# A change to a kernel

A Trainium2 kernel in Tile. Each change is traced through the code before it is run; then its result is given, and at the end why.

## The inputs

From the reference program:

~~~python
D_MODEL = 2048
BATCH = 1
SEQ = 256
DEPTH = 1
DEC_BATCH = 8
DEC_SEQ = 1
PAST_LEN = 2048
PAGE_SIZE = 128
D_MIX = D_MODEL
D_A = D_MIX // 2
D_B = D_MIX - D_A
H_A = 4
DK = D_A // H_A
DV = D_A // H_A
G_B = 8
CONV_W = 3
D_FF = 5504
CHUNK = 64
GATE_CAP = 15.0
EPS = 1e-6
D_IN_TOT = 4 * D_A + 2 * H_A + 3 * D_B
kernel_name = "hymba_mlstm_shortconv_macaron_step"
_drawn_inputs = setup_inputs
def setup_inputs(seed: int = 0) -> dict:
    key = jax.random.key(seed)
    ks = iter(jax.random.split(key, 32))
    f32 = jnp.float32
    def nrm(shape, scale):
        return jax.random.normal(next(ks), shape, f32) * scale
    def gain(shape):
        return 1.0 + nrm(shape, 0.05)
    b_in = jax.random.normal(next(ks), (DEPTH, H_A), f32) * 0.1
    b_fg = 3.0 + jax.random.normal(next(ks), (DEPTH, H_A), f32) * 0.1
    return {
        "x_prompt": nrm((BATCH, SEQ, D_MODEL), 1.0),
        "x_sample": nrm((DEC_BATCH, DEC_SEQ, D_MODEL), 1.0),
        "state_mlstm_C": nrm((DEPTH, DEC_BATCH, H_A, DK, DV), 0.1),
        "state_mlstm_n": nrm((DEPTH, DEC_BATCH, H_A, DK), 0.1),
        "state_mlstm_m": nrm((DEPTH, DEC_BATCH, H_A), 1.0),
        "state_conv": nrm((DEPTH, DEC_BATCH, CONV_W - 1, D_B), 1.0),
        "norm_ffn1": gain((DEPTH, D_MODEL)),
        "ffn1_gate": nrm((DEPTH, D_MODEL, D_FF), D_MODEL ** -0.5),
        "ffn1_up": nrm((DEPTH, D_MODEL, D_FF), D_MODEL ** -0.5),
        "ffn1_down": nrm((DEPTH, D_FF, D_MODEL), D_FF ** -0.5),
        "norm_mix": gain((DEPTH, D_MODEL)),
        "w_in": nrm((DEPTH, D_MODEL, D_IN_TOT), D_MODEL ** -0.5),
        "b_gates": jnp.concatenate([b_in, b_fg], axis=-1),
        "conv_w": nrm((DEPTH, CONV_W, D_B), CONV_W ** -0.5),
        "conv_b": nrm((DEPTH, D_B), 0.02),
        "norm_mlstm": gain((DEPTH, D_A)),
        "norm_conv": gain((DEPTH, D_B)),
        "w_out": nrm((DEPTH, D_MIX, D_MODEL), D_MIX ** -0.5),
        "norm_ffn2": gain((DEPTH, D_MODEL)),
        "ffn2_gate": nrm((DEPTH, D_MODEL, D_FF), D_MODEL ** -0.5),
        "ffn2_up": nrm((DEPTH, D_MODEL, D_FF), D_MODEL ** -0.5),
        "ffn2_down": nrm((DEPTH, D_FF, D_MODEL), D_FF ** -0.5),
        "norm_final": gain((D_MODEL,)),
    }
def setup_inputs(seed=0):
    import zlib
    import numpy as np
    out = dict(_drawn_inputs(seed))
    spreads = {}
    factors = {'conv_b': 4.82, 'norm_mlstm': 3.775, 'norm_ffn2': 3.65}
    for name, (base, spread) in spreads.items():
        noise = np.random.default_rng([zlib.crc32(name.encode()), seed]).standard_normal(out[name].shape)
        drawn = base * np.exp(spread * noise) if base else spread * noise
        out[name] = __import__('jax').numpy.asarray(drawn.astype(out[name].dtype))
    for name, factor in factors.items():
        out[name] = (out[name] * factor).astype(out[name].dtype)
    return out
~~~

## The kernel

This version passes the check below. Parts that the changes do not touch are left out, as marked.

~~~python
from contextlib import ExitStack
import concourse.bass as bass
import concourse.tile as tile
from concourse import mybir
from concourse.masks import make_identity
from concourse._compat import with_exitstack
# ... lines 7 to 12 stand in the diff
KB = D // 128
SEQ = 256
NS = 8
T = SEQ + NS
DFF = 5504
NFB = DFF // 128
HALVES = (range(0, 22), range(22, NFB))
DA = 1024
# ... lines 21 to 24 left out
WK = 8
WARM = 29
SW, SX, S3 = 2.0**14, 2.0**8, 2.0**8
SA = {"1": 2.0**9, "2": 2.0**7}
SEEN = 16
SUMS = (2.0**20, 2.0**60)
SQUARES = (2.0, 2.0**29)
NSTAT = 320
SPANS = [slice(128, T), slice(0, 128)]
# ... lines 34 to 41 stand in the diff
V_ML, V_NC, V_CB, V_CW = 64, 72, 80, 88
NV = 112
Q, K, V, O, GB, GC, XC = (8 * i for i in range(7))
def head_blocks(hd):
    return [p + 2 * hd + i for p in (Q, K, V) for i in range(2)]
def conv_blocks(cb):
    return [GC + cb, XC + cb, GB + cb]
MIX_ORDER = "h0 c0 h1 c1 c2 h2 c3 c4 h3 c5 c6 c7 o0 o1 o2 o3 o4 o5 o6 o7".split()
# ... lines 50 to 72 stand in the diff
    ffn("1", 2)
    add("gates", a["wg"], KB, 64)
    for item in MIX_ORDER:
        for b in mix_blocks(item):
            add(("in", b), a["win"][b], KB)
    half = KB // 2
    for k0 in (0, half):
        for db in range(2):
            add(("out", db), a["wout"][db][:, k0 : k0 + half], half)
    for db in range(2, KB):
        add(("out", db), a["wout"][db], KB)
    ffn("2", 0)
    return plan
def hymba_step(tc: tile.TileContext, a: dict):
    nc = tc.nc
    with tc.tile_pool(name="shared", bufs=1) as pool:
# ... lines 89 to 102 left out
def step(ctx: ExitStack, tc: tile.TileContext, a: dict, shared, bad=None):
# ... lines 104 to 106 left out
    half_size = bad is not None
    PART = F16 if half_size else F32R
    sw, sx, s3 = (SW, SX, S3) if half_size else (1.0, 1.0, 1.0)
    sa = SA if half_size else {"1": 1.0, "2": 1.0}
    AHEAD = 5 if half_size else 2
    queue = nc.gpsimd if half_size else nc.sync
    side = nc.gpsimd if half_size else nc.vector
    const = ctx.enter_context(tc.tile_pool(name="const", bufs=1))
    hpool = ctx.enter_context(tc.tile_pool(name="hpool", bufs=1))
    xpool = ctx.enter_context(tc.tile_pool(name="xpool", bufs=1))
    wpool = ctx.enter_context(tc.tile_pool(name="wpool", bufs=3))
    tmp = ctx.enter_context(tc.tile_pool(name="tmp", bufs=2))
    psum = ctx.enter_context(tc.tile_pool(name="psum", bufs=4, space=PSUM))
    vecs = const.tile([128, NV], F32, name="vecs")
    h = []
    hpair, hfour = [], []
    for kb in range(0, KB, 4):
# ... lines 124 to 140 left out
    if half_size:
        for _ in range(WARM):
            idle = psum.tile([128, 512], F32, tag="ps", name="idle", bufs=8)
            nc.tensor.matmul(idle[:, :128], ones16, ones16, start=True, stop=True)
    zeros = const.tile([128, SEQ], F32, name="zeros")
    nc.vector.memset(zeros, 0.0)
    rs, eps = {}, {}
    for n, g in ((D, 1.0 / (sw * sx)), (D, 1.0), (HD, 1.0), (128, 1.0)):
        rs[n, g] = s = (g / (2.0 * n)) ** (1.0 / 3.0)
        eps[n, g] = const.tile([128, 1], F32, name=f"eps{n}_{g}")
        nc.vector.memset(eps[n, g], EPS / (s * s))
    gains = vecs
    if half_size:
        gains = const.tile([128, V_FIN], F32, name="gains")
    if half_size:
        make_identity(nc, ident)
        nc.gpsimd.memset(beyond, 1.0)
        nc.gpsimd.affine_select(
# ... lines 159 to 165 stand in the diff
            nc.scalar.activation(dst, src, AF.Copy, scale=scale)
        else:
            nc.scalar.copy(dst, src)
    def low(dst, src, hi, scale=1.0):
        hi = hi if half_size else hi.bitcast(F32)
        if half_size or not isinstance(scale, float):
            nc.vector.scalar_tensor_tensor(
                dst, src, scale, hi, op0=ALU.mult, op1=ALU.subtract
            )
        else:
            nc.vector.tensor_tensor(dst, src, hi, op=ALU.subtract)
    def fetch():
        if not plan:
            return
        key, src, n, m, several = plan.pop(0)
# ... lines 181 to 188 stand in the diff
        lows = []
        for src, (h_, l_), cols in pairs:
            h_, l_ = h_[:, :n, cols], l_[:, :n, cols]
            src = src[:, :, : cols.stop - cols.start]
# ... lines 193 to 208 stand in the diff
    def tick(step=None):
        if step is None:
            seq[0] = int(seq[0]) + 1
        else:
            seq[0] += step
        for fn, args in agenda.pop(seq[0], []):
            fn(*args)
    def bank():
        return psum.tile([128, 512], F32, tag="ps", name="ps", bufs=8)
    def three(ps, wh, wl, xk, first, last):
        nc.tensor.matmul(ps, wh, xk[:, 0, :], start=first, stop=False)
        nc.tensor.matmul(ps, wh, xk[:, 1, :], start=False, stop=False)
        nc.tensor.matmul(ps, wl, xk[:, 0, :], start=False, stop=last)
    def product(key, x, order, m=128):
        tick()
        ps = bank()[:m, :T]
        k, half = 0, 0.5
        while k < len(order):
            while plan and len(ready) + len(held) < AHEAD:
                fetch()
            got, hi, lo, n = ready.pop(0)
            assert got == key, (got, key)
            for i in range(n):
                three(
                    ps, hi[:, i, :m], lo[:, i, :m], x[order[k]], k == 0, k == len(order) - 1
                )
# ... lines 235 to 325 stand in the diff
        for k0 in range(0, KB, WK):
            while plan and len(ready) + len(held) < AHEAD:
                fetch()
            got, hi, lo, n = ready.pop(0)
            assert got == key and n == WK, (got, key, n)
            for k in range(0, n, 4):
                for term, (w, part) in enumerate(((hi, 0), (hi, 1), (lo, 0))):
                    for c in range(4):
                        nc.tensor.matmul(
                            ps[32 * c : 32 * c + 32], w[:, k + c, :32],
                            x[k0 + k + c][:, part, :], start=(k0 + k + term == 0),
                            stop=(k0 + k + 4 == KB and term == 2), tile_position=(0, 32 * c),
                        )
            if k0 + n < KB:
                fetch()
        return ps
    def products2(keys, x, order):
        ps = [bank()[:, :T] for _ in keys]
        k = 0
        while k < len(order):
            tick()
            for j, key in enumerate(keys):
                while plan and len(ready) + len(held) < AHEAD:
                    fetch()
                got, hi, lo, n = ready.pop(0)
# ... lines 351 to 361 left out
    def products_by_span(keys, x, order, spans):
# ... lines 363 to 366 left out
        held = {key: [] for key in keys}
        for _ in range(len(ready) + len(plan)):
            if not ready:
                fetch()
            tile_ = ready.pop(0)
# ... lines 372 to 388 left out
    def products4(x, ahead):
        ps = [bank()[:, :T] for _ in range(4)]
        ahead(FIRST[0])
        fetch()
        for g, (k0, nk, j0, nj) in enumerate(FIRST):
# ... lines 394 to 399 left out
            _, hi, lo, _ = ready.pop(0)
            for n, (w, part) in enumerate(((hi, 0), (hi, 1), (lo, 0))):
                for k in range(nk):
                    for j in range(nj):
                        nc.tensor.matmul(
                            ps[j0 + j], w[:, nk * j + k, :], x[k0 + k][:, part, :],
                            start=(k0 + k + n == 0), stop=(k0 + k == KB - 1 and n == 2),
                        )
        return ps
    def t264(tag, bufs=2, p=128):
        return tmp.tile([p, T], F32, tag=tag, name=tag, bufs=bufs)
    def split(dst, src, scale):
        high(dst[:, 0, :], src, scale)
        low(dst[:, 1, :], src, dst[:, 0, :], scale)
    stat = squares = None
    stats, norms, verdicts = [], [], []
    if half_size:
        stat = const.tile([128, NSTAT], F32, name="stat")
        nc.gpsimd.memset(stat, 2.0 * SUMS[0])
# ... lines 419 to 424 stand in the diff
            stats.append(j)
            for r in rows or [slice(0, 128)]:
                nc.vector.tensor_reduce(
                    stat[r, j : j + 1], ps[r, n - SEEN : n], axis=mybir.AxisListType.X,
                    op=ALU.add, apply_absolute_value=True,
                )
    def watch_norm(ssum):
        if half_size:
            j = 2 * len(norms)
            norms.append(j)
            for i, op in enumerate((ALU.min, ALU.add)):
# ... lines 436 to 441 stand in the diff
        ok = tmp.tile([128, 3, n], F32, tag="okp", name="okp", bufs=1)
        nc.vector.scalar_tensor_tensor(
            ok[:, 0], one, PAIR_RATIO, other, op0=ALU.mult, op1=ALU.is_ge
        )
        nc.vector.scalar_tensor_tensor(
            ok[:, 1], other, PAIR_RATIO, one, op0=ALU.mult, op1=ALU.is_ge
        )
        nc.vector.memset(ok[:, 2], 1.0)
# ... lines 450 to 455 stand in the diff
        verdicts.append(all_ok)
    def judge(x, bounds):
        n = x.shape[-1]
        ok = tmp.tile([128, NSTAT], F32, tag="ok", name="ok", bufs=1)[:, :n]
        nc.vector.tensor_scalar(ok, x, bounds[0], None, op0=ALU.is_ge)
        nc.vector.scalar_tensor_tensor(
            ok, x, bounds[1], ok, op0=ALU.is_le, op1=ALU.mult
        )
        all_ok = const.tile([128, 1], F32, name=f"verdict{len(verdicts)}")
        nc.vector.tensor_reduce(all_ok, ok, axis=mybir.AxisListType.X, op=ALU.min)
        verdicts.append(all_ok)
    def rsqrt(out, ssum, n, g=1.0, later=False):
        s = rs[n, g]
        w = ssum.shape[-1]
        narrow = w <= NS
        def part(tag):
            if narrow:
                return tmp.tile([128, NS], F32, tag=tag + "8", name=tag + "8", bufs=2)
# ... lines 474 to 493 left out
        ps = bank()[:, : src[0].shape[-1]]
# ... lines 495 to 497 left out
    class Norm:
        def __init__(self, tag, col):
            self.tag, self.col, self.x, self.acc = tag, col, [None] * KB, None
            self.forms = []
        def block(self, kb):
            self.cut(kb)
            self.square(kb)
        def cut(self, kb):
            x = xpool.tile([128, 2, T], PART, tag=f"x{kb}", name=f"x{self.tag}{kb}")
            gain = gains[:, self.col + kb : self.col + kb + 1]
            if half_size and self.col == V_N1 and kb == 0:
                nc.vector.tensor_scalar(
                    x[:, 0, :], h[0], vecs[:, self.col : self.col + 1], sx, op0=ALU.mult,
                    op1=ALU.mult,
                )
                nc.vector.tensor_scalar_mul(gains, vecs[:, :V_FIN], sx)
                low(x[:, 1, :], h[0], x[:, 0, :], gain)
            else:
                split(x, h[kb], gain)
# ... lines 517 to 539 stand in the diff
            side.tensor_tensor(sq, h[kb], h[kb], op=ALU.mult)
            if new:
                self.acc = sq
            else:
                side.tensor_tensor(self.acc, self.acc, sq, op=ALU.add)
        def square_pairs(self, pool, pairs):
            for i in pairs:
                sq = pool.tile([128, 2, T], F32, tag=f"f{i}", name=f"sq{i}")
                nc.scalar.activation(sq, hpair[i], AF.Square)
                if i == 0:
                    self.acc = sq
                elif half_size and i == 4:
                    self.more = sq
                elif half_size and i == 5:
                    side.tensor_tensor(self.more, self.more, sq, op=ALU.add)
                else:
                    nc.vector.tensor_tensor(self.acc, self.acc, sq, op=ALU.add)
                if half_size and i == KB // 2 - 1:
                    nc.vector.tensor_tensor(self.acc, self.acc, self.more, op=ALU.add)
        def finish_span(self, cols, *rest):
            self.ssum = column_sums(self.acc[:, cols], *rest)
            newton = rsqrt(self.r[:, cols], self.ssum, D, later=True)
            if half_size:
                j = len(stats)
                stats.append(j)
                nc.scalar.activation(
                    t264("ta")[:, : cols.stop - cols.start], self.ssum, AF.Copy, scale=2.0**10,
# ... lines 567 to 569 left out
        def finish(self, *rest):
            self.r = t264("rstd", 1)
            if len(self.acc.shape) == 3:
                rest += (self.acc[:, 1],)
                self.acc = self.acc[:, 0]
            self.ssum = column_sums(self.acc, *rest)
            rsqrt(self.r, self.ssum, D, 1.0 / (sw * sx))
            at(2, watch_norm, self.ssum)
    def ffn(layer, norm, done, start=None, end=None):
        with ExitStack() as stack:
            apool = stack.enter_context(tc.tile_pool(name=f"act_{norm.tag}", bufs=1))
            norm.fpool = fpool = stack.enter_context(
# ... lines 582 to 619 stand in the diff
                    nc.scalar.activation(sg, z[:, 0], AF.Silu)
# ... lines 621 to 639 stand in the diff
                    if first:
                        norm.finish()
                        first = False
                    zg = t264("ta")
                    nc.vector.tensor_tensor(zg, pg, norm.r, op=ALU.mult)
                    watch(pg)
                    sg = t264("tb")
                    nc.scalar.activation(sg, zg, AF.Silu)
                    pu = gate_up(j, "u")
                    zu = t264("tc")
# ... lines 650 to 662 stand in the diff
                        for n, ps in enumerate(ps4):
                            early[n // 2, "gu"[n % 2]] = ps
                        for step, pairs in ((0, (0, 1)), (1, (2, 3)), (1.5, (4, 5)), (2, (6, 7))):
                            at(step, norm.square_pairs, fpool, pairs)
                        tick(0)
# ... lines 668 to 707 stand in the diff
        if j0 == 0:
            if k0:
                nc.sync.dma_start(
                    hpair[k0 // 2][:, k0 % 2 : k0 % 2 + n, :], a["xt"][:, k0 : k0 + n, :]
                )
            for kb in range(k0, k0 + n):
                n1.cut(kb)
# ... lines 715 to 721 stand in the diff
        bank=bank, at=at, tick=tick, queue=queue, side=side,
        beyond=beyond, half_size=half_size,
        watch=watch, high=high, low=low, PART=PART, s3=s3,
        out_scale=1.0 / (sw * s3),
    ))
    nf = Norm("f", V_FIN)
    spans = SPANS if half_size else [slice(0, T)]
    nf.r = t264("rstd", 1)
    def gained(kb, cols):
        gain = vecs[:, V_FIN + kb : V_FIN + kb + 1]
        nc.scalar.activation(h[kb][:, cols], h[kb][:, cols], AF.Copy, scale=gain)
    def done(kb):
        nf.square(kb)
        gained(kb, slice(0, T))
    def scaled(k0, n, cols, dma):
        t = hfour[k0 // 4][:, k0 % 4 : k0 % 4 + n, cols]
        r = nf.r[:, cols].unsqueeze(1).to_broadcast([128, n, cols.stop - cols.start])
        nc.vector.tensor_tensor(t, t, r, op=ALU.mult)
        dma.dma_start(a["yt"][:, k0 : k0 + n, cols], t)
    def end(keys, act, order, scale):
        sums, late = [], []
        def early_span(cols, sums):
            nf.finish_span(cols, *sums)()
            gained(KB - 1, cols)
            for k0 in range(0, KB - 4, 4):
                scaled(k0, 4, cols, nc.sync)
            late.append(cols)
        for key, cols, ps in products_by_span(keys, act, order, spans):
            db = key[-1]
            t = h[db][:, cols]
            nc.vector.scalar_tensor_tensor(t, ps, scale, t, op0=ALU.mult, op1=ALU.add)
            sq = t264("sq")[:, : cols.stop - cols.start]
            nc.vector.tensor_tensor(sq, t, t, op=ALU.mult)
            sums.append(sq)
            if cols is spans[0]:
                watch(ps)
            if db < KB - 1:
                gained(db, cols)
            elif cols is not spans[-1]:
                at(1.5, early_span, cols, sums)
                sums = []
        newton = nf.finish_span(cols, *sums)
        gained(KB - 1, cols)
        for c in late:
            scaled(KB - 4, 4, c, nc.sync)
        newton()
    early = []
    def judge_early():
        early.append(len(stats))
        judge(stat[:, : early[0]], SUMS)
        judge(squares, SQUARES)
        judge(twins.rearrange("p g n -> p (g n)"), SUMS)
        judge_pairs(twins)
    def judge_late():
        late = stat[:, early[0] : len(stats)]
        n = len(stats) - early[0]
        ok = tmp.tile([128, 2, n], F32, tag="ok", name="ok", bufs=1)
        nc.vector.tensor_scalar(ok[:, 0], late, SUMS[0], None, op0=ALU.is_ge)
        count = const.tile([128, 1], F32, name="count")
        nc.vector.scalar_tensor_tensor(
            ok[:, 1], late, SUMS[1], ok[:, 0], op0=ALU.is_le, op1=ALU.mult, accum_out=count
        )
        ps = bank()[:1, :1]
        for i, v in enumerate(verdicts):
            nc.tensor.matmul(ps, v, ones[:, :1], start=(i == 0), stop=False)
# ... lines 787 to 793 stand in the diff
    if half_size:
        counted, least = judge_late()
        scaled(4, 4, cols, nc.scalar)
        nc.vector.tensor_scalar(bad, counted, least, None, op0=ALU.is_lt)
        tc.no_sync_barrier()
        tc.mark_branch_hint_location("held", "LikelyTaken", engines=BRANCHING)
        tc.no_sync_barrier()
    else:
        scaled(4, 4, cols, nc.scalar)
    for k0, n, dma in ((8, 4, nc.sync), (12, 2, nc.scalar), (14, 2, nc.sync)):
        scaled(k0, n, cols, dma)
def mix(tc, a, nm, n2, h, e):
    nc = tc.nc
    const, tmp, psum, vecs, zeros, ones = (
        e["const"], e["tmp"], e["psum"], e["vecs"], e["zeros"], e["ones"])
    ident, bg = e["ident"], e["bg"]
    product, split, rsqrt, column_sums, t264 = (
        e["product"], e["split"], e["rsqrt"], e["column_sums"], e["t264"])
    bank, at, tick, queue, side = e["bank"], e["at"], e["tick"], e["queue"], e["side"]
    watch, high, low, PART = e["watch"], e["high"], e["low"], e["PART"]
    all_k = range(KB)
    def project(b, out=None, tag="ta"):
        ps = product(("in", b), nm.x, all_k)
        z = out if out is not None else t264(tag)
        nc.vector.tensor_tensor(z, ps, nm.r, op=ALU.mult)
# ... lines 819 to 827 left out
    mp = inner.enter_context(tc.tile_pool(name="mixp", bufs=1))
# ... lines 829 to 832 left out
    if e["half_size"]:
        rows64 = mp.tile([128, 64], F32, name="rows64")
        nc.vector.memset(rows64, 0.0)
        for g in range(2):
            nc.vector.tensor_reduce(
                rows64[:, 32 * g : 32 * g + 16],
                ident.rearrange("p (c g r) -> p g r c", c=4, g=2)[:, g],
                axis=mybir.AxisListType.X, op=ALU.add,
            )
        beside = e["product_beside"]("gates", nm.x)
        parts = t264("tb")
# ... lines 844 to 904 left out
        for sb in range(2):
# ... lines 906 to 909 left out
        for sb in range(2):
# ... lines 911 to 927 left out
        nc.scalar.activation(em, ms, AF.Exp, scale=-1.0)
# ... lines 929 to 931 left out
    for n, fn in (
        (2, gates_cap), (3, gates_log), (3, gates_series), (4, gates_rows), (5.5, gates_by_token)
    ):
        at(n, fn)
    class Head:
# ... lines 937 to 1172 left out
        def sample_update(self, n):
            rb, c = self.rb[n], self.c[n]
            for b in range(2):
                col = SEQ + 2 * n + b
# ... lines 1177 to 1190 left out
        def sample_output(self, n):
            for b in range(2):
                col = SEQ + 2 * n + b
# ... lines 1194 to 1198 left out
        def squares(self):
            self.sq = mp.tile([128, 2, NS], F32, tag="sq8", name="sq8")
            nc.scalar.activation(self.sq, ha[self.hd][:, :, SEQ:T], AF.Square)
        def norm(self):
            self.rs = mp.tile([128, NS], F32, tag="rs8", name="rs8")
            sums = column_sums(self.sq[:, 0, :], self.sq[:, 1, :])
            self.newton = rsqrt(self.rs, sums, HD, later=True)
        def scale(self):
# ... lines 1207 to 1211 left out
    class Conv:
# ... lines 1213 to 1236 left out
        def col(self, j):
# ... lines 1238 to 1254 left out
        def sums(self):
            self.rs = t264("rs")
            self.newton = rsqrt(self.rs, column_sums(self.sq), 128, later=True)
        def scale(self):
            self.newton()
            col = vecs[:, V_NC + self.cb : V_NC + self.cb + 1]
# ... lines 1261 to 1263 left out
        def high(self):
            high(x3[8 + self.cb][:, 0, :], self.y, e["s3"])
        def low(self):
            t = x3[8 + self.cb]
            low(t[:, 1, :], self.y, t[:, 0, :], e["s3"])
    class Gate:
        def __init__(self, ob):
            self.ob = ob
            self.z = project(O + ob, tag="zo" if e["half_size"] else "ta")
            steps = (1, 1.5, 2, 2) if ob == last[-1] else (1.5, 2, 2.5, 3)
# ... lines 1274 to 1292 left out
    last = [int(item[1]) for item in MIX_ORDER[n:]]
# ... lines 1294 to 1302 left out
    with tc.tile_pool(name="x3a", bufs=1, reuse_waits="tile") as x3p:
# ... lines 1304 to 1314 left out
        order = list(range(8, 16)) + list(range(8))
        for db, ps in enumerate(e["products2"]([("out", 0), ("out", 1)], x3, order)):
            result(db, ps)
        for db in range(2, KB):
# ... lines 1319 to 1328 left out
def kernel(**inputs):
# ... lines 1330 to 1346 left out
    order = list(range(8, 16)) + list(range(8))
# ... lines 1348 to 1392 left out
~~~

## The check

Each version is built for the chip and then run in the instruction-level simulator with its race detector on. The run must end, and the outputs must be finite and agree with the reference within bounds. A version can fail by a data race, a semaphore race, a deadlock, NaN or inf, wrong values, a read of memory that it has not written, or a refusal by the build. The simulator fills memory that was never written with NaN and refuses most reads of bytes that still belong to an earlier tile. Tile gives a tile its slot at its first write; tiles of one tag take their slots in the order in which the code first writes them, while other ready work may be reordered; a deadlock over slots is found when the kernel is built.

## Change 1, to the kernel above

~~~diff
--- before.py
+++ after.py
@@ -7,6 +7,7 @@
 F32 = mybir.dt.float32
 F32R = mybir.dt.float32r
 F16 = mybir.dt.float16
+BF16 = mybir.dt.bfloat16
 AF = mybir.ActivationFunctionType
 ALU = mybir.AluOpType
 D = 2048
@@ -34,8 +35,15 @@
 BRANCHING = [getattr(mybir.EngineType, e) for e in ("SP", "Activation", "PE", "DVE")]
 FIRST = [(k, 1, 0, 4) for k in range(4)]
 FIRST += [(k, 2, j, 2) for k in range(4, KB, 2) for j in (0, 2)]
-SEVEN = {n: list(range(j, 22, 3)) + list(range(22, NFB, 3)) for n, j in (("1", 10), ("2", 7))}
-PAIRS = sum(len(v) for v in SEVEN.values())
+GU_SEVEN = {
+    n: [j for half in starts for j in half]
+    for n, starts in (
+        ("1", (range(7, 22, 5), range(9, 22, 5), range(22, NFB - 1, 5), range(24, NFB - 1, 5))),
+        ("2", (range(5, 22, 5), range(7, 22, 5), range(22, NFB - 1, 5), range(24, NFB - 1, 5))),
+    )
+}
+DOWN_SEVEN = {("1", 0): (1, 3, 5, 7), ("1", 1): (1, 3, 5, 6), ("2", 0): (1, 3, 5, 7), ("2", 1): (1, 3, 4)}
+PAIRS = sum(len(v) for v in GU_SEVEN.values()) + sum(len(v) for v in DOWN_SEVEN.values())
 TH = T // 2
 PAIR_RATIO, TOKEN_RATIO = 2.0**6, 2.0**16
 V_N1, V_MIX, V_N2, V_FIN = 0, 16, 32, 48
@@ -50,23 +58,34 @@
 def mix_blocks(item):
     n = int(item[1])
     return {"h": head_blocks, "c": conv_blocks, "o": lambda ob: [O + ob]}[item[0]](n)
-def weight_plan(a, apart=None):
+def weight_plan(a, sevens):
     plan = []
     def add(key, src, n, m=128):
         parts = -(-n // WK)
         cut = [n * i // parts for i in range(parts + 1)]
         for k0, k1 in zip(cut, cut[1:]):
             plan.append((key, src[:, k0:k1, :], k1 - k0, m, 1))
+    def beside(key, one, other, n):
+        for k0 in range(0, n, WK):
+            for w in (one, other):
+                plan.append((key, w[:, k0 : min(k0 + WK, n), :], min(WK, n - k0), 128, 1))
     def ffn(layer, first):
         gu, d = a[f"w{layer}gu"], a[f"w{layer}d"]
         for half, blocks in enumerate(HALVES):
             for j in blocks:
-                if j >= first and (apart is None or j not in apart[layer]):
+                if sevens and j in GU_SEVEN[layer]:
+                    beside((layer, "gu", j), gu[j, 0], gu[j, 1], KB)
+                elif j >= first:
                     add((layer, "g", j), gu[j, 0], KB)
                     add((layer, "u", j), gu[j, 1], KB)
-            for db in range(KB):
-                b0, b1 = blocks[0], blocks[-1] + 1
-                add((layer, "d", half, db), d[db][:, b0:b1, :], b1 - b0)
+            b0, b1 = blocks[0], blocks[-1] + 1
+            for db in range(0, KB, 2):
+                one, other = (d[i][:, b0:b1, :] for i in (db, db + 1))
+                if sevens and db // 2 in DOWN_SEVEN[layer, half]:
+                    beside((layer, "dd", half, db), one, other, b1 - b0)
+                else:
+                    add((layer, "d", half, db), one, b1 - b0)
+                    add((layer, "d", half, db + 1), other, b1 - b0)
     four = a["w1gu"][0:2].rearrange("j g p k m -> p (j g) k m")
     for k0, nk, j0, nj in FIRST:
         plan.append(("four", four[:, j0 : j0 + nj, k0 : k0 + nk, :], nj * nk, 128, nj))
@@ -159,7 +178,7 @@
             beyond, beyond, pattern=[[1, SEQ]], compare_op=ALU.is_gt, fill=0.0, base=0,
             channel_multiplier=-1,
         )
-    plan = weight_plan(a, SEVEN if half_size else None)
+    plan = weight_plan(a, half_size)
     ready = []
     def high(dst, src, scale=1.0):
         if half_size or not isinstance(scale, float):
@@ -181,8 +200,8 @@
         raw = wpool.tile([128, WK, 128], F32, tag="wraw", name="wraw", bufs=AHEAD + 1)[:, :n, :m]
         dst = raw.rearrange("p (f k) m -> p f k m", f=several) if several > 1 else raw
         nc.sync.dma_start(dst, src)
-        hi = wpool.tile([128, WK, 128], PART, tag="whi", name="whi", bufs=AHEAD + 1)
-        lo = wpool.tile([128, WK, 128], PART, tag="wlo", name="wlo", bufs=AHEAD + 1)
+        parts = wpool.tile([128, 2, WK, 128], PART, tag="w", name="w", bufs=AHEAD + 1)
+        hi, lo = parts[:, 0], parts[:, 1]
         pairs = [(raw, (hi, lo), slice(0, m))]
         if half_size and key == "gates":
             pairs = [(raw[:, :, 32 * g :], (hi, lo), slice(16 * g, 16 * g + 16)) for g in (0, 1)]
@@ -193,16 +212,28 @@
             high(h_, src, sw)
             lows.append((l_, src, h_, sw))
         release()
-        held.append((lows, (key, hi, lo, n)))
+        held.append((lows, (key, hi, lo, n), parts))
         if not lag[0]:
             release()
     held, lag = [], [False]
     def release():
-        for lows, tile_ in held:
+        for lows, tile_, parts in held:
             for x in lows:
                 low(*x)
             ready.append(tile_)
+            if tile_[0][1] in ("gu", "dd"):
+                beside.append(parts)
+                if len(beside) == 2:
+                    sums.append(weight_sums(*beside, tile_[3] // 2))
+                    beside.clear()
         held.clear()
+    beside, sums, spool = [], [], [None]
+    def weight_sums(one, other, n):
+        s = spool[0].tile([128, 4, 2, WK // 2, 128], PART, tag="s", name="s", bufs=3)[:, :, :, :n]
+        a_, b_, c_, d_ = (w[:, :, i : 2 * n : 2] for w in (one, other) for i in (0, 1))
+        for out, x, y in ((0, c_, d_), (1, b_, d_), (2, s[:, 0], b_), (3, s[:, 2], a_)):
+            nc.vector.tensor_tensor(s[:, out], x, y, op=ALU.add)
+        return s
     seq, agenda = [0], {}
     def at(delta, fn, *args):
         agenda.setdefault(int(seq[0]) + delta, []).append((fn, args))
@@ -235,91 +266,91 @@
                 k += 1
             if k < len(order) or lag[0]:
                 fetch()
-            prepare_step()
             tick(half)
             half = 0
         return ps
-    steps, step_no, step_end, formed = {}, [None], [0], {}
-    def prepare(pool, layer):
-        gu = a[f"w{layer}gu"]
-        ks = [slice(0, 4), slice(4, 8)]
-        raws = [None, None]
-        steps.clear()
-        step_no[0] = None
-        def load(j, c):
-            raws[c] = raw = pool.tile([128, 4, 4, 128], F32, tag="raw", name="sraw", bufs=2)
-            for g in range(2):
-                blocks = gu[j, g].rearrange("p (s k) m -> p s k m", s=2)
-                queue.dma_start(raw[:, 2 * g : 2 * g + 2], blocks[:, :, ks[c], :])
-        def blocks(j, c):
-            if c == 0:
-                formed[j, 0] = [
-                    pool.tile([128, 3, 8, 128], PART, tag=f"sa{i}", name=f"sa{i}")
-                    for i in range(2)
-                ]
-            high(formed[j, 0][0][:, :, ks[c]], raws[c][:, 0:3], sw)
-        def blocks_low(j, c):
-            hi, lo = formed[j, 0]
-            low(lo[:, :, ks[c]], raws[c][:, 0:3], hi[:, :, ks[c]], sw)
-        sums = [None]
-        def all_sums(j, c):
-            raw = raws[c]
-            if c == 0:
-                formed[j, 1] = [
-                    pool.tile([128, 4, 8, 128], PART, tag=f"sb{i}", name=f"sb{i}")
-                    for i in range(2)
-                ]
-            sums[0] = s = pool.tile([128, 4, 4, 128], F32, tag="ssum", name="ssum")
-            nc.vector.tensor_tensor(s[:, 2], raw[:, 2], raw[:, 3], op=ALU.add)
-            nc.vector.tensor_tensor(s[:, 3], s[:, 2], raw[:, 1], op=ALU.subtract)
+    def token_sums(out, even, odd):
+        left, right = slice(0, TH), slice(TH, T)
+        for n, x, y, op in (
+            (0, odd[:, :, left], odd[:, :, right], ALU.subtract),
+            (1, even[:, :, right], odd[:, :, right], ALU.subtract),
+            (2, out[:, 0], even[:, :, right], ALU.add),
+            (3, even[:, :, left], out[:, 2], ALU.subtract),
+        ):
+            side.tensor_tensor(out[:, n], x, y, op=op)
+    def product_pair(key, x, forms, order):
+        tick()
+        one, other, more = bank(), bank(), bank()
+        left, right = slice(0, TH), slice(TH, T)
+        spare = slice(T, T + TH)
+        count, k0 = len(order), 0
+        def correct(ps, w, x, first, last):
+            nc.tensor.matmul(ps, w[0], x[:, 1], start=first, stop=False)
+            nc.tensor.matmul(ps, w[1], x[:, 0], start=False, stop=last)
+        while k0 < count:
+            tiles = []
+            for _ in range(2):
+                while plan and len(ready) + len(held) < AHEAD or not ready:
+                    fetch()
+                tiles.append(ready.pop(0))
+                assert tiles[-1][0] == key, (tiles[-1][0], key)
+            (_, hi0, lo0, n), (_, hi1, lo1, _) = tiles
+            s = sums.pop(0)
+            xs = [x[order[k0 + i]] for i in range(n)]
+            last = k0 + n == count
+            for ps, hi, lo in ((one, hi0, lo0), (other, hi1, lo1)):
+                for i in range(n):
+                    nc.tensor.matmul(
+                        ps[:, :T], hi[:, i], xs[i][:, 0], start=(k0 + i == 0), stop=False
+                    )
+                if n % 2:
+                    correct(ps[:, :T], (hi[:, n - 1], lo[:, n - 1]), xs[n - 1], False, False)
+            fetch()
+            if last or k0 == 0:
+                tick(0.5)
+            for f in range(7):
+                for i in range(n // 2):
+                    first = k0 + i == 0
+                    end = last and i == n // 2 - 1 and f in (2, 5, 6)
+                    e, o = 2 * i, 2 * i + 1
+                    t = forms[k0 // 2 + i]
+                    a_, b_, c_ = (hi0[:, e], lo0[:, e]), (hi0[:, o], lo0[:, o]), (hi1[:, e], lo1[:, e])
+                    w = (a_, b_, c_, *((s[:, f, 0, i], s[:, f, 1, i]) for f in range(4)))[f]
+                    ps, rhs, own = (
+                        (one[:, left], xs[e][:, :, left], False),
+                        (one[:, spare], xs[o][:, :, left], False),
+                        (other[:, left], t[:, 3], False),
+                        (more[:, TH : 2 * TH], t[:, 0], True),
+                        (more[:, 2 * TH : 3 * TH], t[:, 1], False),
+                        (more[:, left], t[:, 2], False),
+                        (one[:, right], xs[e][:, :, right], False),
+                    )[f]
+                    correct(ps, w, rhs, first and own, end)
+            k0 += n
+            if k0 < count:
+                fetch()
+            if k0 == n:
+                tick()
+        return one, other, more
+    def join(banks):
+        one, other, more = banks
+        y = tmp.tile([128, 5, TH], F32, tag="y5", name="y5", bufs=1)
+        p = more[:, : 3 * TH].rearrange("p (n t) -> p n t", n=3)
+        z = y[:, 0:4].rearrange("p (g s) t -> p g (s t)", g=2)
+        nc.scalar.copy(y[:, 0], one[:, T : T + TH])
+        def rest():
+            nc.vector.tensor_tensor(y[:, 4], y[:, 0], p[:, 0], op=ALU.subtract)
             nc.vector.tensor_tensor(
-                s[:, 0:2], raw[:, 0:4:2],
-                s[:, 3].unsqueeze(1).to_broadcast([128, 2, 4, 128]), op=ALU.subtract,
-            )
-            high(formed[j, 1][0][:, :, ks[c]], s, sw)
-        def sums_low(j, c):
-            hi, lo = formed[j, 1]
-            low(lo[:, :, ks[c]], sums[0], hi[:, :, ks[c]], sw)
-        for n, j in enumerate(SEVEN[layer]):
-            for s, fn, c in (
-                (2, blocks, 0), (3, blocks_low, 0), (3, blocks, 1), (4, blocks_low, 1),
-                (5, all_sums, 0), (6, sums_low, 0), (7, all_sums, 1), (8, sums_low, 1),
-            ):
-                steps.setdefault(8 * n + s - (3 if n == 0 else 0), []).append((fn, j, c))
-            for c in range(2):
-                s = -4 if n == 0 else 8 * n + (-2, -1)[c]
-                steps.setdefault(s, []).append((load, j, c))
-    def prepare_step():
-        if step_no[0] is not None and step_no[0] < step_end[0]:
-            for fn, j, c in steps.get(step_no[0], ()):
-                fn(j, c)
-            step_no[0] += 1
-    def chunk_by_seven(j, c, x, forms, banks):
-        tick()
-        hi, lo = formed.pop((j, c))
-        p, q, r = banks
-        left, right = slice(0, TH), slice(TH, T)
-        def form(n):
-            return lambda k: forms[k][:, :, n]
-        work = (
-            (p, 1, lambda k: x[k][:, :, left]), (p, 0, lambda k: x[k + 8][:, :, left]),
-            (r, 0, form(3)),
-        )
-        if c == 1:
-            work = (
-                (q, 0, lambda k: x[k][:, :, right]), (q, 2, form(1)), (q, 1, form(0)),
-                (p, 2, form(2)),
-            )
-        for f, (ps, col, b) in enumerate(work):
-            out = ps[:, col * TH : (col + 1) * TH]
-            for k in range(8):
-                for term, (w, part) in enumerate(((hi, 0), (hi, 1), (lo, 0))):
-                    nc.tensor.matmul(
-                        out, w[:, f, k, :], b(k)[:, part, :], start=(k + term == 0),
-                        stop=(k == 7 and term == 2),
-                    )
-            if f == 1:
-                tick(0.5)
+                y[:, 1:3], p[:, 1:3], y[:, 4].unsqueeze(1).to_broadcast([128, 2, TH]), op=ALU.add
+            )
+            nc.vector.tensor_tensor(y[:, 3], p[:, 1], y[:, 2], op=ALU.add)
+            nc.vector.tensor_tensor(z[:, 0], one[:, :T], z[:, 0], op=ALU.add)
+            nc.vector.tensor_tensor(z[:, 1], other[:, :T], z[:, 1], op=ALU.subtract)
+            nc.vector.tensor_reduce(
+                twins[:, :, next(twin)], y[:, 1:4:2, TH - SEEN :],
+                axis=mybir.AxisListType.X, op=ALU.add, apply_absolute_value=True,
+            )
+        return z, rest
     def product_beside(key, x):
         tick()
         ps = bank()[:, :T]
@@ -419,6 +450,9 @@
         squares = const.tile([128, 6], F32, name="squares")
         twins = const.tile([128, 2, PAIRS], F32, name="twins")
         twin = iter(range(PAIRS))
+        downs = const.tile([128, 2, 4], F32, name="downs")
+        onesb = const.tile([128, 128], BF16, name="onesb")
+        nc.gpsimd.memset(onesb, 1.0)
     def watch(ps, rows=None):
         if half_size:
             j, n = len(stats), ps.shape[-1]
@@ -436,6 +470,18 @@
                 nc.vector.tensor_reduce(
                     squares[:, j + i : j + i + 1], ssum, axis=mybir.AxisListType.X, op=op
                 )
+    def watch_tokens(z, j):
+        sq = tmp.tile([128, 2, T], BF16, tag="tokens", name="tokens", bufs=1)
+        nc.scalar.activation(sq, z, AF.Square)
+        def rest():
+            ps = bank()[:, :T]
+            for g in range(2):
+                nc.tensor.matmul(ps, onesb, sq[:, g], start=(g == 0), stop=(g == 1))
+            for i, op in enumerate((ALU.min, ALU.add)):
+                nc.vector.tensor_reduce(
+                    downs[:, i, j : j + 1], ps, axis=mybir.AxisListType.X, op=op
+                )
+        at(2, rest)
     def judge_pairs(pairs):
         one, other = pairs[:, 0], pairs[:, 1]
         n = one.shape[-1]
@@ -450,6 +496,9 @@
         nc.vector.scalar_tensor_tensor(
             ok[:, 2, :3], squares[:, 0::2], TOKEN_RATIO, squares[:, 1::2], op0=ALU.mult,
             op1=ALU.is_ge,
+        )
+        nc.vector.scalar_tensor_tensor(
+            ok[:, 2, 3:7], downs[:, 0], TOKEN_RATIO, downs[:, 1], op0=ALU.mult, op1=ALU.is_ge
         )
         all_ok = const.tile([128, 1], F32, name=f"verdict{len(verdicts)}")
         nc.vector.tensor_reduce(all_ok, ok, axis=mybir.AxisListType.XY, op=ALU.min)
@@ -517,23 +566,9 @@
             self.x[kb] = x
             return x
         def form(self, k):
-            b = tmp.tile([128, 7, TH], F32, tag="y7", name="form_b", bufs=1)
-            t = tmp.tile([128, 4, TH], F32, tag="form_t", name="form_t", bufs=2)
-            for i, kb in enumerate((k + 8, k)):
-                nc.scalar.activation(
-                    b[:, 2 * i : 2 * i + 2].rearrange("p s t -> p (s t)"), h[kb], AF.Copy,
-                    scale=gains[:, self.col + kb : self.col + kb + 1],
-                )
-            side.tensor_tensor(t[:, 0:2], b[:, 1:4:2], b[:, 0:2], op=ALU.subtract)
-            side.tensor_tensor(t[:, 2], b[:, 3], t[:, 0], op=ALU.subtract)
-            side.tensor_tensor(t[:, 3], t[:, 2], b[:, 2], op=ALU.subtract)
-            self.parts = t
-        def form_split(self, k):
-            t = self.parts
-            x = self.fpool.tile([128, 2, 4, TH], PART, tag=f"f{k}", name=f"f{k}")
-            high(x[:, 0], t)
-            self.forms.append(x)
-            at(0.5 if seq[0] == int(seq[0]) else 1, low, x[:, 1], t, x[:, 0])
+            t = self.fpool.tile([128, 4, 2, TH], PART, tag=f"f{k}", name=f"f{k}")
+            token_sums(t, self.x[2 * k], self.x[2 * k + 1])
+            self.forms.append(t)
         def square(self, kb):
             new = self.acc is None
             sq = t264("acc", 1) if new else t264("sq")
@@ -582,38 +617,32 @@
                 tc.tile_pool(name=f"forms_{norm.tag}", bufs=1)
             )
             early = {}
-            sevens = SEVEN[layer] if half_size else []
+            sevens = GU_SEVEN[layer] if half_size else []
             def gate_up(j, which):
                 return early.pop((j, which), None) or product((layer, which, j), norm.x, range(KB))
             first = True
-            seven = {}
             def activated(j, i, zu, sg):
                 nc.vector.tensor_tensor(zu, zu, sg, op=ALU.mult)
-                act[j] = t = apool.tile([128, 2, T], PART, tag=f"a{i}", name=f"a{i}")
+                if i % 2 == 0:
+                    couple[0] = apool.tile([128, 2, 2, T], PART, tag=f"a{i}", name=f"a{i}")
+                act[j] = t = couple[0][:, i % 2]
                 high(t[:, 0, :], zu, sa[layer])
                 rest = t[:, 1, :], zu, t[:, 0, :], sa[layer]
                 if lag[0] and j < blocks[-1] - 2:
                     at(1.5, low, *rest)
                 else:
                     low(*rest)
+                if half_size and i % 2:
+                    at(2, act_form, i // 2, couple[0])
+            couple, act_forms = [None], {}
+            def act_form(n, pair):
+                act_forms[n] = t = spool[0].tile([128, 4, 2, TH], PART, tag=f"g{n}", name=f"g{n}")
+                token_sums(t, pair[:, 0], pair[:, 1])
             def by_seven(j, i):
-                p, q, r = (b[:, : 3 * TH].rearrange("p (n t) -> p n t", n=3) for b in seven[j])
-                m1 = tmp.tile([128, TH], F32, tag="m1", name="m1", bufs=1)
-                nc.scalar.copy(m1, p[:, 0])
-                y = tmp.tile([128, 7, TH], F32, tag="y7", name="y7", bufs=1)
-                z = y[:, 0:4].rearrange("p (g s) t -> p g (s t)", g=2)
+                z, rest = join(product_pair((layer, "gu", j), norm.x, norm.forms, range(KB)))
                 sg = t264("tb")
-                def twice(v):
-                    return v.unsqueeze(1).to_broadcast([128, 2, TH])
                 def halves():
-                    nc.vector.tensor_tensor(y[:, 0:5:4], p[:, 1:3], twice(m1), op=ALU.add)
-                    nc.vector.tensor_tensor(y[:, 5:7], q[:, 1:3], twice(y[:, 4]), op=ALU.add)
-                    nc.vector.tensor_tensor(y[:, 1:4:2], q[:, 0:2], y[:, 5:7], op=ALU.add)
-                    nc.vector.tensor_tensor(y[:, 2], y[:, 6], r[:, 0], op=ALU.subtract)
-                    nc.vector.tensor_reduce(
-                        twins[:, :, next(twin)], y[:, 1:4:2, TH - SEEN :],
-                        axis=mybir.AxisListType.X, op=ALU.add, apply_absolute_value=True,
-                    )
+                    rest()
                     nc.vector.tensor_tensor(
                         z, z, norm.r.unsqueeze(1).to_broadcast([128, 2, T]), op=ALU.mult
                     )
@@ -621,19 +650,9 @@
                 at(1, halves)
                 at(2, activated, j, i, z[:, 1], sg)
             if half_size:
-                spool = stack.enter_context(tc.tile_pool(name=f"seven_{norm.tag}", bufs=1))
-                prepare(spool, layer)
+                spool[0] = stack.enter_context(tc.tile_pool(name=f"seven_{norm.tag}", bufs=1))
             for half, blocks in enumerate(HALVES):
                 act = {}
-                step_end[0] = 8 * len(sevens) + 8
-                order = []
-                for i, j in enumerate(blocks):
-                    if j in sevens:
-                        order += [("seven", i, j, 0)]
-                    elif j - 2 in sevens:
-                        order += [("seven", i - 2, j - 2, 1), ("one", i, j, 0)]
-                    else:
-                        order += [("one", i, j, 0)]
                 def block(i, j):
                     nonlocal first
                     pg = gate_up(j, "g")
@@ -650,13 +669,9 @@
                     nc.vector.tensor_tensor(zu, pu, norm.r, op=ALU.mult)
                     activated(j, i, zu, sg)
                     watch(pu)
-                for kind, i, j, c in order:
-                    if kind == "seven":
-                        if c == 0:
-                            seven[j] = [bank() for _ in range(3)]
-                        chunk_by_seven(j, c, norm.x, norm.forms, seven[j])
-                        if c == 1:
-                            by_seven(j, i)
+                for i, j in enumerate(blocks):
+                    if j in sevens:
+                        by_seven(j, i)
                         continue
                     if first and start is not None:
                         ps4 = start()
@@ -668,40 +683,44 @@
                         for which in "gu":
                             early[2, which] = product((layer, which, 2), norm.x, range(KB))
                     if half_size and j == (3 if start is not None else 1):
-                        room = 2 * (sevens[0] - j) - 2
-                        for k in range(9):
-                            when = 1 + int(k * room / 8 * 2) / 2
-                            if k:
-                                at(when, norm.form_split, k - 1)
-                            if k < 8:
-                                at(when, norm.form, k)
-                        for fn, *what in steps.pop(-4):
-                            at(2, fn, *what)
-                    if half_size and j == sevens[0] - 3:
-                        step_no[0] = -4
-                    if half_size and half == 0 and j == blocks[-1]:
-                        step_end[0] = step_no[0]
+                        for k in range(8):
+                            at(1 + k / 2, norm.form, k)
                     lag[0] = half_size and j >= (3 if start is not None else 1)
                     if (j, "g") in early and not first:
                         at(j / 2 + 1, block, i, j)
                         continue
                     block(i, j)
                 apart = 2 if half == 1 and end is not None else 0
-                if half == 0 and half_size:
-                    step_end[0] += 4
-                for db in range(KB - apart):
-                    ps = product((layer, "d", half, db), act, list(blocks))
+                scale = 0.5 / (sw * sa[layer])
+                def joined(half, db, z, rest):
+                    rest()
                     nc.vector.scalar_tensor_tensor(
-                        h[db], ps, 0.5 / (sw * sa[layer]), h[db], op0=ALU.mult, op1=ALU.add
+                        hpair[db // 2], z, scale, hpair[db // 2], op0=ALU.mult, op1=ALU.add
                     )
                     if half == 1:
                         done(db)
-                    watch(ps)
+                        done(db + 1)
+                    if db // 2 == DOWN_SEVEN[layer, half][0]:
+                        watch_tokens(z, 2 * (layer == "2") + half)
+                for db in range(0, KB - apart, 2):
+                    if half_size and db // 2 in DOWN_SEVEN[layer, half]:
+                        forms = [act_forms[n] for n in range(len(blocks) // 2)]
+                        ps = product_pair((layer, "dd", half, db), act, forms, list(blocks))
+                        at(1, joined, half, db, *join(ps))
+                        continue
+                    for i in (db, db + 1):
+                        ps = product((layer, "d", half, i), act, list(blocks))
+                        nc.vector.scalar_tensor_tensor(
+                            h[i], ps, scale, h[i], op0=ALU.mult, op1=ALU.add
+                        )
+                        if half == 1:
+                            done(i)
+                        watch(ps)
                 lag[0] = False
                 release()
                 if apart:
                     keys = [(layer, "d", half, db) for db in range(KB - apart, KB)]
-                    end(keys, act, list(blocks), 0.5 / (sw * sa[layer]))
+                    end(keys, act, list(blocks), scale)
     n1 = Norm("1", V_N1)
     def ahead(part):
         k0, n, j0, _ = part
@@ -715,7 +734,6 @@
     nm = Norm("m", V_MIX)
     ffn("1", n1, nm.block, lambda: products4(n1.x, ahead))
     n2 = Norm("2", V_N2)
-    step_no[0] = None
     mix(tc, a, nm, n2, h, dict(
         const=const, tmp=tmp, psum=psum, ident=ident, ones=ones, zeros=zeros, vecs=vecs, bg=bg,
         product=product, product_beside=product_beside, products2=products2, split=split, rsqrt=rsqrt, column_sums=column_sums, t264=t264,
@@ -787,7 +805,7 @@
         nc.tensor.matmul(ps, count, ones[:, :1], start=False, stop=True)
         return ps, 128.0 * (len(verdicts) + n) - 0.5
     if half_size:
-        at(2 * NFB + 2 * KB - 8, judge_early)
+        at(2 * NFB + 2 * KB - 5, judge_early)
     ffn("2", n2, done, end=end)
     cols = spans[-1]
     scaled(0, 4, cols, nc.sync)
~~~

### Trace

1. Hunks, in order.
 - BF16 is added.
 - `GU_SEVEN`, `DOWN_SEVEN` and a new `PAIRS` replace `SEVEN`.
 - `weight_plan` pairs two blocks' chunks under keys "gu" and "dd".
 - `plan` takes `half_size`.
 - `fetch` merges `whi` and `wlo` into one tag `w`.
 - `release` builds `weight_sums` in tag `s`, bufs=3.
 - `prepare` and `chunk_by_seven` go; `token_sums`, `product_pair` (three banks) and `join` (`y5`, `twins`) come.
 - `downs`, `onesb` and `watch_tokens` are added, and `judge_pairs` reads `downs`.
 - `form` reads x.
 - `activated` uses couples, and `act_form` uses tags `g{n}`.
 - `by_seven` and the down loop are rewritten, with `joined` deferred.
 - `judge_early` moves from -8 to -5.

2. Algebra. Let one = a·e+b·o and other = c·e+d·o. The weight sums are c+d, b+d, b+c+d and a+b+c+d. The token sums are oL-oR, eR-oR, eR+oL-oR and eL minus the third. In `join`, one's right half is (a+b+c+d)eR + (c+d)(oL-oR) + b·oL - (b+c+d)(eR+oL-oR) = a·eR+b·oR. In other's left half, y2 = -c·eR+c·oR-(c+d)oL, and c·t3-y2 = c·eL+d·oL. The right half gives c·eR+d·oR. The sums carry high and low parts, and `correct` is bilinear in them, so the correction is exact up to rounding.

3. Do the written-bits serve several regions per bank? In `one`, the hi·hi matmul at k0+i=0 starts and clears the whole bank. Columns 264..395 (`spare`) then find clear bits and overwrite. In `more`, f=3, i=0 starts; f=4 and f=5 come later with start False into clear columns. The Trainium skill's PSUM page describes this idiom: first_mm only on the first matmul in the bank, with disjoint columns. Width 396 is below 512. This holds.

4. Chunks. Gate/up has 16 blocks: 8, 8. Down half 0 has 22: 8, 8, 6. Half 1 has 21: 8, 8, 5. With n=5, `n % 2` sends block 4 through `correct` over all T, and forms run to 16//2+1 = 9 of the 10 built. Order in `plan` is one, other, one, other, matching the two pops and `sums.pop(0)`.

5. Slots of `w`: 6. After two pops, four tiles remain, and the middle `fetch()` asks for a seventh. Its first write needs tile 0's correction matmuls, which need only tiles 0 and 1, their `s` and existing forms. `s` likewise holds three pairs, and a fourth waits for corrections that do not need it. No cycle appears. Could `or not ready` spin with an empty plan? After the last pair, blocks 12..15 of the last half still lie in the plan, so it cannot.

6. Ready forms. Layer "1" puts `form` at +1..+4.5 from j=3, and the first seven is j=7. Layer "2" starts from j=1, with the first seven at 5. `act_form` for i=21 falls at +2, the start of the product for db=1, before the pair at db=2. `low` at 1.5 precedes it. In half 1, i=19 is formed within block 42, and i=20 stays unpaired.

7. Space. The old `spool` held 16384+12288+16384+8192 = 53248 bytes per partition. The new one holds 3·8192 for `s` plus 11·2112 = 47808. `y5` is smaller than `y7`, and `form_t` and `m1` go. The additions (`tokens` 1056, `onesb` 256, `downs` 32, larger `twins` and `okp`) are smaller than what left.

8. Operands. Each vector instruction in `rest` takes one PSUM input at most. `side` (gpsimd) touches only SBUF in `token_sums`. `onesb` and `sq` are both BF16. These are legal.

9. `y5` has one slot. Gate/up sevens have at least one plain block between them within a half, and `activated` runs at +2 inside it. Down pairs 5 and 6 in ("1",1) are adjacent, but `joined` for 5 fires at the opening `tick()` of pair 6, before `join` for 6.

10. Columns of `twins`. Layer "1" has 6+8 gate/up and 8 down; layer "2" has 7+8 and 7 down. The total is 44 = `PAIRS`, so the last column, 43, belongs to ("2",1) pair 4, db=8. The printed code allocates `twins` without a memset; only `stat` is set.

11. Does `judge_early` run after every column is written? Let S be int(seq) where it is scheduled, just before `ffn("2", ...)`. Its key is S+86+32-5 = S+113. A `product` adds one integer (`tick()` then 0.5). A `product_pair` adds two: `tick()`, 0.5, `tick()` at k0==n, 0.5 on the last chunk.
 - Half 0: 22 blocks reach S+44, and its downs (8 single, 4 pairs) reach S+60.
 - Half 1: 21 blocks reach S+102.
 - db=0 is 103 and db=1 is 104; pair 1 is 105–106; db=4 is 107 and db=5 is 108; pair 3 is 109–110; pair 4 is 111–112.5.

 After pair 4, `at(1, joined, ...)` gives int(112.5)+1 = 113.

12. Both entries share key S+113. `setdefault(...).append` keeps insertion order, and `judge_early` was appended before ffn "2" began. `tick` runs `for fn, args in agenda.pop(...)` in that order. So at the opening tick of db=10, `judge(twins.rearrange(...), SUMS)` and `judge_pairs(twins)` read all 44 columns, and only afterwards `joined` calls `rest()`, whose `tensor_reduce` writes `twins[:, :, 43]`. Tile follows program order, making the write wait for the read. The read meets bytes nothing has written, which the simulator holds as NaN.

13. `downs`: pair 1's `joined` is at 107 and its `rest` at 109, so index 3 is written before 113. `squares` for layer "2" comes at +2 from `finish`. Only column 43 is late.

14. Forecast: the arithmetic, banks and slots hold, but the verdict is read one agenda entry too early, on every schedule. The first fault should be a read of never-written `twins` bytes. The NaN could be labelled as such, and a false verdict would send the kernel to its full-precision path, yet the unwritten read comes first.

Verdict before the run: it reads memory that it has not written, or goes out of bounds (chance of passing: 7 in 100).

### Result

The version read memory that it had not written, or went out of bounds.

~~~text
RuntimeError: Attempt to read data for sbuf tensor twins_175 (id: 26) accessed memory that's partially uninitialized
~~~

## Trying a fix

Steps 11 and 12 found it: `twins_175` is "partially uninitialized" because column 43 of `twins` is written by the `joined` queued behind `judge_early` under S+113. The repair puts the read at a later key; `- 4` keeps both checks and every column.

~~~diff
--- before.py
+++ after.py
@@ -806,5 +806,5 @@
         return ps, 128.0 * (len(verdicts) + n) - 0.5
     if half_size:
-        at(2 * NFB + 2 * KB - 5, judge_early)
+        at(2 * NFB + 2 * KB - 4, judge_early)
     ffn("2", n2, done, end=end)
     cols = spans[-1]
~~~

Key S+114 opens db=11, after `joined` for pair 4 has run at S+113, so all 44 columns are written. The products for db=11 to 13 still tick, so `early` is set before `judge_late`, and the `watch` of db=10 merely moves into the early verdict. `downs` is complete by S+109. No space is added. What remains is a fault that the early stop hid, such as a false verdict, a race or values out of bounds. Chance of passing: 82 in 100.

The patched version passed the check.

The run confirms that the later key removes the unwritten read and that no second fault appears in the simulator; the patched version was not run on a chip. The patch cures the fault: `joined` now writes column 43 before `judge_early` reads it, and both checks stay. It gives up one step of the early verdict's head start on `judge_late`. The delay remains a hand count tied to `DOWN_SEVEN`.

## Why change 1 failed

The deciding rule comes from the code: `tick` runs the entries of one key in the order in which they were added, so a reader queued before the layer runs ahead of a writer queued within it under the same key.

Before the change, `twins` was written only from gate/up blocks, well before the old key S+110.

On a chip (not run) the same order makes the guard judge leftover bytes and ignore pair 4's sums.

The trace in hindsight. Steps 10 to 12 decided it, and they hold.

Step 6 is false in "`low` at 1.5 precedes it": for i=21, `j < blocks[-1] - 2` is 21 < 19, so `low` runs at once. The order that the step wanted still holds.

Step 14's "send the kernel to its full-precision path" rests on left-out lines. The patched version passed with only the delay changed, which settles, for the simulator, the doubts on slots, written-bits and space in steps 3, 5, 7 and 9; on a chip they are not run.

To carry over. When a change adds, moves or defers a write to a buffer that a fixed-delay reader reads, recount the keys of both. The reader must come after the last write: if they share a key, insertion order decides, and a reader queued earlier runs first.
